# A change to a kernel

A Trainium2 kernel in Tile. Each change is traced through the code before it is run; then its result is given, and at the end why.

## The inputs

From the reference program:

~~~python
D_MODEL = 2048
BATCH = 1
SEQ = 256
DEPTH = 2
CTX_LEN = 256
GRID_W = 64
CHUNK = 128
EPS = 1e-6
A_HEADS = 4
A_DIM = 128
A_WIDTH = A_HEADS * A_DIM
B_HEADS = 8
B_KV_HEADS = 2
HEAD_DIM = 128
B_GROUP = B_HEADS // B_KV_HEADS
B_WIDTH = B_HEADS * HEAD_DIM
B_KV_WIDTH = B_KV_HEADS * HEAD_DIM
WINDOW = 128
ROPE_THETA = 10000.0
ROPE_FREQS = HEAD_DIM // 4
C_GROUPS = 4
C_DIM = 128
C_WIDTH = C_GROUPS * C_DIM
MIX_WIDTH = A_WIDTH + B_WIDTH + C_WIDTH
SPLIT_SIZES = (A_WIDTH, A_WIDTH, A_WIDTH, B_WIDTH, B_KV_WIDTH, B_KV_WIDTH, B_WIDTH, C_WIDTH, C_WIDTH)
IN_COLS = 3 * A_WIDTH + 2 * B_WIDTH + 2 * B_KV_WIDTH + 2 * C_WIDTH
NEG_INF = -1e30
kernel_name = "hybrid_gmlp_swa_fnet_diffusion_trunk"
_drawn_inputs = setup_inputs
def setup_inputs(seed: int = 0) -> dict:
    key = jax.random.key(seed)
    ks = jax.random.split(key, 20)
    nrm = jax.random.normal
    f32 = jnp.float32
    return {
        "x": nrm(ks[0], (BATCH, SEQ, D_MODEL), f32),
        "c": nrm(ks[1], (BATCH, D_MODEL), f32),
        "ctx": nrm(ks[2], (BATCH, CTX_LEN, D_MODEL), f32),
        "c_ctx": nrm(ks[3], (D_MODEL,), f32),
        "w_mod": nrm(ks[4], (DEPTH, D_MODEL, 3 * D_MODEL), f32) * D_MODEL ** -0.5,
        "b_mod": nrm(ks[5], (DEPTH, 3 * D_MODEL), f32) * 0.01,
        "g_pre": 1.0 + 0.01 * nrm(ks[6], (DEPTH, D_MODEL), f32),
        "g_post": 1.0 + 0.01 * nrm(ks[7], (DEPTH, D_MODEL), f32),
        "w_in": nrm(ks[8], (DEPTH, D_MODEL, IN_COLS), f32) * D_MODEL ** -0.5,
        "w_out": nrm(ks[9], (DEPTH, MIX_WIDTH, D_MODEL), f32) * MIX_WIDTH ** -0.5,
        "g_sgu": 1.0 + 0.01 * nrm(ks[10], (DEPTH, A_WIDTH), f32),
        "w_sgu": nrm(ks[11], (DEPTH, A_HEADS, CHUNK, CHUNK), f32) * CHUNK ** -0.5,
        "b_sgu": nrm(ks[12], (DEPTH, A_HEADS, CHUNK), f32) * 0.01,
        "sink": nrm(ks[13], (DEPTH, B_HEADS), f32) * 0.5,
        "w_fourier": nrm(ks[14], (DEPTH, C_GROUPS, C_DIM, C_DIM), f32) * C_DIM ** -0.5,
        "b_fourier": nrm(ks[15], (DEPTH, C_GROUPS, C_DIM), f32) * 0.01,
    }
def setup_inputs(seed=0):
    import zlib
    import numpy as np
    out = dict(_drawn_inputs(seed))
    spreads = {}
    factors = {'b_mod': 3.051,
     'g_pre': 5.301,
     'g_post': 7.411,
     'g_sgu': 8.0,
     'b_sgu': 8.0,
     'sink': 8.0,
     'b_fourier': 8.0}
    for name, (base, spread) in spreads.items():
        noise = np.random.default_rng([zlib.crc32(name.encode()), seed]).standard_normal(out[name].shape)
        drawn = base * np.exp(spread * noise) if base else spread * noise
        out[name] = __import__('jax').numpy.asarray(drawn.astype(out[name].dtype))
    for name, factor in factors.items():
        out[name] = (out[name] * factor).astype(out[name].dtype)
    return out
~~~

## The kernel

This version passes the check below. Parts that the changes do not touch are left out, as marked.

~~~python
from contextlib import ExitStack
import concourse.bass as bass
import concourse.tile as tile
from concourse import mybir
from concourse._compat import with_exitstack
F32 = mybir.dt.float32
F32R = mybir.dt.float32r
BF16 = mybir.dt.bfloat16
AF = mybir.ActivationFunctionType
ALU = mybir.AluOpType
P = 128
D = 2048
KT = D // P
S = 256
T = 2 * S
EPS = 1e-6
SCALE = 128 ** -0.5
NEG = -1e30
ORDER = [0, 1, 2, 3, 12, 13, 14, 15, 4, 5, 6, 7, 8, 9, 10, 11]
PAIRS, ALONE = [0], list(range(KT))
COL = dict(au=0, av=512, ag=1024, q=1536, k=2560, v=2816, bg=3072, cx=4096, cg=4608)
def units():
    u = []
    u += [("av", COL["av"], 512, 4 * i, 4) for i in range(4)]
    u += [("au01", COL["au"], 256, 8 * i, 8) for i in range(2)]
    u += [(f"au{h}", COL["au"] + 128 * h, 128, 0, 16) for h in (2, 3)]
    u += [(f"cx{h}", COL["cx"] + 128 * h, 128, 0, 16) for h in range(4)]
    u += [(f"ag{h}", COL["ag"] + 128 * h, 128, 0, 16) for h in range(4)]
    u += [(f"cg{h}", COL["cg"] + 128 * h, 128, 0, 16) for h in range(4)]
    u += [(f"k{h}", COL["k"] + 128 * h, 128, 0, 16) for h in range(2)]
    u += [("v", COL["v"], 256, 8 * i, 8) for i in range(2)]
    u += [(f"q{h}", COL["q"] + 128 * h, 128, 0, 16) for h in range(8)]
    u += [(f"bg{h}", COL["bg"] + 128 * h, 128, 0, 16) for h in range(8)]
    return u
UNITS = units()
UIDX = {}
for _i, _u in enumerate(UNITS):
    UIDX.setdefault(_u[0], []).append(_i)
CONST = [("ident", 128), ("sel", 2), ("selq", 32), ("cos", 256), ("sin", 256), ("cc", 128), ("sc", 128),
         ("m0", 128), ("ct", 256), ("nst", 256)]
COFF, _o = {}, 0
for _n, _w in CONST:
    COFF[_n] = (_o, _w)
    _o += _w
NCONST = _o
NFIRST = 162
NKEEP = COFF["m0"][0]
VEC = [("bmod", 48), ("gpre", 16), ("gpost", 16), ("gsgu", 4), ("bf", 4)]
VOFF, _o = {}, 0
for _n, _w in VEC:
    VOFF[_n] = (_o, _w)
    _o += _w
NVEC = _o
@with_exitstack
def trunk_kernel(ctx: ExitStack, tc: tile.TileContext, xT, xhalf, cT, wss, wsl, wmod, win, wout0, wout1, const, vec, rows,
                 wmat, bs, sink, out):
    nc = tc.nc
    V, A, G, PE, DMA = nc.vector, nc.scalar, nc.gpsimd, nc.tensor, nc.sync
    pool = ctx.enter_context(tc.tile_pool(name="sb", bufs=1))
    psum = ctx.enter_context(tc.tile_pool(name="ps", bufs=1, space=bass.MemoryType.PSUM))
    W2K = 7
    cnt = [0]
    def sb(shape, dt, tag, bufs=1):
        cnt[0] += 1
        return pool.tile(shape, dt, tag=tag, bufs=bufs, name=f"{tag}_{cnt[0]}")
    def w2k(shape, dt=F32):
        return sb(shape, dt, "w2k", W2K)
    def mm_ps(name="mm"):
        cnt[0] += 1
        return psum.tile([P, 512], F32, tag="mm", bufs=6, name=f"ps_{name}_{cnt[0]}")
    def ms_ps(name="ms"):
        cnt[0] += 1
        return psum.tile([P, 512], F32, tag="ms", bufs=2, name=f"ps_{name}_{cnt[0]}")
    yo = [sb([P, T], F32, f"yo{k}") for k in range(KT)]
    ct = sb([P, KT, 2], F32, "ct")
    vecs = sb([P, 2, NVEC], F32, "vecs")
    cst = sb([P, NKEEP - P], F32, "cst")
    ones = sb([P, P], F32, "ones")
    V.memset(ones, 1.0)
    mhalf8 = sb([P, 8], F32, "mhalf")
    mhalf = mhalf8[:, 0:4]
    V.memset(mhalf, -0.5)
    zero8 = sb([P, 8], F32, "zero8")
    V.memset(zero8, 0.0)
    zero4 = zero8[:, 0:4]
    msx = mhalf8[:, 4:6]
    cs = sb([P, KT, 2], F32, "cs")
    cpad = sb([P, KT, 32], F32, "kt0")
    V.memset(cpad, 0.0)
    unit = sb([P, 4, 2, 16], F32, "red", 2).rearrange("p (u a) b c -> p u (a b c)", u=2)[:, :, 0:32]
    V.memset(unit, 0.0)
    for i in range(2):
        V.memset(unit[:, i, i:i + 1], 1.0)
    class low:
        def __init__(self, n):
            self.n = n
        def __enter__(self):
            self.p = tc.cur_priority
            tc.cur_priority = self.p + self.n
        def __exit__(self, *a):
            tc.cur_priority = self.p
    def cc(name):
        o, w = COFF[name]
        return cst[:, o - P:o - P + w]
    def vc(l, name):
        o, w = VOFF[name]
        return vecs[:, l, o:o + w]
    identr = sb([P, P], F32R, "identr")
    ident = identr.bitcast(F32)
    gs = [sb([P, KT, 2], F32, f"gs{l}") for l in range(2)]
    sh = [sb([P, KT, 2], F32, f"sh{l}") for l in range(2)]
    gg0 = sb([P, KT, 2], F32, "gg0")
    g1 = []
    def mod_cols(l, cb, ps8):
        what, j0 = cb // 4, (cb % 4) * 4
        b = vc(l, "bmod")[:, cb * 4:cb * 4 + 4].unsqueeze(2).to_broadcast([P, 4, 2])
        sl = slice(j0, j0 + 4)
        if what == 0:
            V.tensor_tensor(out=sh[l][:, sl], in0=ps8, in1=b, op=ALU.add)
        else:
            dst = (gs[l] if what == 1 else gg0)[:, sl]
            g = vc(l, "gpre" if what == 1 else "gpost")[:, sl].unsqueeze(2).to_broadcast([P, 4, 2])
            V.scalar_tensor_tensor(out=dst, in0=ps8, scalar=1.0 if what == 1 else 0.0, in1=b,
                                   op0=ALU.add, op1=ALU.add)
            V.tensor_tensor(out=dst, in0=dst, in1=g, op=ALU.mult)
    class Mod:
        N = 2 * P
        def __init__(self, k):
            self.k, self.done, self.ps = k, 0, None
        def load(self):
            k, self.w = self.k, []
            for kg in range(4):
                odd = ("hh14 hl14", "hh15 hl15") if k < 8 else ("yo0 yo1", "yo2 yo3")
                tags = (("mraw", "mraw", "macc", "vv"), ("mg", "mgl") + odd)[k % 2][kg].split()
                step = 4 // len(tags)
                for kk, tag in zip(range(0, 4, step), tags):
                    w = sb([P, step, self.N], F32, tag, 2 if tag == "mraw" else 1)
                    DMA.dma_start(w, wsl[ALONE.index(k), kg][:, kk:kk + step])
                    self.w += [w[:, i] for i in range(step)]
        def rounds(self, n=4):
            if self.ps is None:
                self.ps = ms_ps("mod")
            for kg in range(self.done, self.done + n):
                for kk in range(4):
                    PE.matmul(self.ps[32 * kk:32 * kk + 32, 0:self.N], cpad[:, kg * 4 + kk], self.w[kg * 4 + kk],
                              start=kg == 0, stop=kg == 3, tile_position=(0, 32 * kk))
            self.done += n
        def turn(self):
            self.r = w2k([P, self.N])
            V.transpose(self.r, self.ps[:, 0:self.N])
        def cols(self):
            ps = ms_ps("modc")
            rv = self.r.rearrange("p (j q c) -> p j q c", q=4, c=32)
            for q in range(4):
                PE.matmul(ps[32 * q:32 * q + 32, 0:4], cc("selq"), rv[:, :, q, 0:2], start=True, stop=True,
                          tile_position=(0, 32 * q))
            mod_k(self.k, ps[:, 0:4].rearrange("p (j s) -> p j s", s=2))
    def mod_k(k, v):
        bm = vc(0, "bmod")
        V.scalar_tensor_tensor(out=gs[0][:, k], in0=v[:, 0], scalar=1.0, in1=bm[:, 16 + k:17 + k].to_broadcast([P, 2]),
                               op0=ALU.add, op1=ALU.add)
        V.tensor_tensor(out=gs[0][:, k], in0=gs[0][:, k], in1=vc(0, "gpre")[:, k:k + 1].to_broadcast([P, 2]),
                        op=ALU.mult)
        V.tensor_tensor(out=sh[0][:, k], in0=v[:, 1], in1=bm[:, k:k + 1].to_broadcast([P, 2]), op=ALU.add)
    class Aside(Mod):
        def __init__(self, k):
            super().__init__(k)
            self.w, self.E = [], G if k in POOLED else V
            self.acc = sb([P, 2, self.N], F32, SUMS[k])
        def load_piece(self):
            i = len(self.w)
            self.w.append(sb([P, 2, self.N], F32, RING[self.k].split()[i]))
            DMA.dma_start(self.w[i], wsl[ALONE.index(self.k), i // 2][:, i % 2 * 2:i % 2 * 2 + 2])
        def step(self, i):
            for kk in range(2 * i, 2 * i + 2 if i < PARTS else 0):
                for s in range(2):
                    if kk == 0:
                        self.E.tensor_scalar(out=self.acc[:, s], in0=self.w[i][:, kk % 2], scalar1=cs[:, kk, s:s + 1],
                                             scalar2=None, op0=ALU.mult)
                    else:
                        self.E.scalar_tensor_tensor(out=self.acc[:, s], in0=self.w[i][:, kk % 2],
                                                    scalar=cs[:, kk, s:s + 1], in1=self.acc[:, s],
                                                    op0=ALU.mult, op1=ALU.add)
        def rounds(self, n=4):
            self.done += n
            if self.done == 4:
                self.ps = ms_ps("mod")
                todo = [(cpad[:, kk], self.w[kk // 2][:, kk % 2]) for kk in range(2 * PARTS, KT)]
                todo += [(unit[:, s], self.acc[:, s]) for s in range(2)]
                for i, (st, mv) in enumerate(todo):
                    c = slice(32 * (i % 4), 32 * (i % 4) + 32)
                    PE.matmul(self.ps[c, 0:self.N], st, mv, start=i < 4, stop=i >= len(todo) - 4,
                              tile_position=(0, 32 * (i % 4)))
    def mod_dve(l, cb, red):
        acc = sb([P, 2, 512], F32, "macc")
        for kg in range(4):
            for kk in range(4):
                if kk % 2 == 0:
                    w = sb([P, 2, 512], F32, "mraw", 2)
                    DMA.dma_start(w, wmod[(cb - 8) if l == 0 else 4 + cb, kg][:, kk:kk + 2])
                for s in range(2):
                    c = cs[:, kg * 4 + kk, s:s + 1]
                    if kg == 0 and kk == 0:
                        V.tensor_scalar(out=acc[:, s], in0=w[:, kk % 2], scalar1=c, scalar2=None, op0=ALU.mult)
                    else:
                        V.scalar_tensor_tensor(out=acc[:, s], in0=w[:, kk % 2], scalar=c, in1=acc[:, s],
                                               op0=ALU.mult, op1=ALU.add)
                if kk % 2 and (kg < 3 or kk < 3):
                    yield
        t = sb([P, 2, 512], F32, "mraw", 2)
        for s in range(2):
            V.transpose(t[:, s], acc[:, s])
            V.tensor_reduce(out=red[:, s], in_=t[:, s].rearrange("p (b j) -> p b j", j=32),
                            axis=mybir.AxisListType.X, op=ALU.add)
        yield
    def mod_four(l, cbs):
        red = sb([P, 4, 2, 16], F32, "red", 2)
        for i, cb in enumerate(cbs):
            yield from mod_dve(l, cb, red[:, i])
        later.add(mod_end(l, cbs, red), 45.0)
    def mod_end(l, cbs, red):
        ps = ms_ps("modc")
        for q in range(4):
            PE.matmul(ps[32 * q:32 * q + 32, 0:32], cc("selq"),
                      red.rearrange("p c s (j q) -> p c s j q", q=4)[:, :, :, :, q], start=True, stop=True,
                      tile_position=(0, 32 * q))
        for i, cb in enumerate(cbs):
            mod_cols(l, cb, ps[:, 8 * i:8 * i + 8].rearrange("p (s j) -> p j s", s=2))
        yield 0.0
    def mod_gate1():
        for c, tag in enumerate(("ctrh", "ctrl", "nstrh", "nstrl")):
            acc = sb([P, 512], F32, tag)
            for kk in range(KT):
                if kk % 2 == 0:
                    w = sb([P, 2, 512], F32, "mraw", 2)
                    DMA.dma_start(w, wmod[12 + c, kk // 4][:, kk % 4:kk % 4 + 2])
                if kk == 0:
                    V.tensor_scalar(out=acc, in0=w[:, 0], scalar1=cs[:, 0, 0:1], scalar2=None, op0=ALU.mult)
                else:
                    V.scalar_tensor_tensor(out=acc, in0=w[:, kk % 2], scalar=cs[:, kk, 0:1], in1=acc,
                                           op0=ALU.mult, op1=ALU.add)
                if kk % 2 and kk < KT - 1:
                    yield
            g1.append(acc)
            yield
    def gate1(c):
        r = [sb([P, 512], F32, tag) for tag in ("ws", "bsb")]
        for i in range(2):
            DMA.dma_start(r[i], rows[None, i, c * 512:(c + 1) * 512].to_broadcast([P, 512]))
        parts = split_into(w2k([P, 512], F32R), w2k([P, 512], F32R), g1[c])
        yield YG
        ps = ms_ps("gate")
        for i, t in enumerate(parts):
            PE.matmul(ps, state["ones"], t, start=i == 0, stop=i == 1)
        V.tensor_tensor(out=g1[c], in0=r[0], in1=ps, op=ALU.add)
        V.tensor_tensor(out=g1[c], in0=g1[c], in1=r[1], op=ALU.mult)
        yield 0.0
    def mod_rest():
        yield from mod_four(0, range(8, 12))
        yield from mod_four(1, range(4, 8))
        yield from mod_four(1, range(0, 4))
        while "acc" not in state:
            yield
        yield from mod_gate1()
    state = {"ctx": [], "phase": "", "owed": 0.0}
    mods = mod_rest()
    LAG = 400
    YF = [5.0, 2.8], [6.6, 6.4]
    RATE = dict(au0=2, cx0=2.2, ag0=2.2, cg0=2.2, k0=2, v0=2, q0=1.8, bg0=2.2, out0=2.8,
                k1=2.5, v1=2.5, q1=1, bg1=0.3, out1=1.4)
    NEAR = [0] * 14 + [1, 2, 3]
    LOADS = [1, 1, 1, 2, 1, 1, 1, 1, 1, 0, 2, 0, 1, 1, 1, 0]
    SPLITS = [1, 1, 1, 2, 0, 1, 1, 1, 1, 1, 0, 2, 0, 1, 1, 1]
    ASIDE = {10: {5: 2, 6: 2, 7: 2, 8: 2},
             15: {9: 2, 10: 2, 11: 1, 12: 2, 13: 1}}
    POOLED, PARTS = (9, 13), 7
    RING = {9: "hh12 hl12 hl10 hh13 hh12 hl12 hl10 hh13", 10: "ctrl nstrl kt1 ws bsb hh11 hl11 ctrl",
            13: "yo4 yo5 yo6 yo7 yo4 yo5 yo6 yo7", 15: "yo8 nstrl kt1 ws bsb yo9 yo10 yo11"}
    SUMS = {9: "hh10", 10: "ctrh", 13: "hl13", 15: "nstrh"}
    LOWC = 60
    YT = 3.0
    GATES = {2: 0, 14: 1}, {14: 2}, {12: 3}, {}
    YG = 6.5
    WARM = 4
    YH = 2.0
    NX, LATE = 4, 12
    YX, YC, YE = [2.4, 1.4, 1.8], 1.5, 5.0
    YQ, YA, YB = [5.5, 6.0], [10.0, 8.6], [3.8, 4.0]
    def pace():
        state["owed"] += RATE.get(state["phase"], 0.0) / 2
        while state["owed"] >= 1:
            state["owed"] -= 1
            with low(LAG), tc.issue_after(W.last.ins):
                next(mods, None)
    class Later:
        def __init__(self):
            self.now, self.tasks = 0.0, []
        def add(self, gen, delay=0.0):
            self.tasks.append([self.now + delay, gen])
        def step(self, t):
            d = next(t[1], None)
            if d is None:
                self.tasks.remove(t)
            else:
                t[0] = max(t[0], self.now) + d
        def tick(self, dt):
            self.now += dt
            for t in list(self.tasks):
                if t[0] <= self.now:
                    self.step(t)
        def flush(self):
            while self.tasks:
                self.step(min(self.tasks, key=lambda t: t[0]))
    later = Later()
    HELD, EARLY = 2, 2
    OUT = list(range(8, KT)) + list(range(8))
    NHI, NLO, NRAW = 4, 4, 3
    TAIL = [(("hl0 hl1", 1), ("hl2 hl3", 1)), (("hl4 hl5", 1), ("hl6 hl7", 1)),
            (("mraw", 2), ("mraw", 2)), (("macc", 1), ("ws bsb", 1)),
            (("yo8 yo9", 1), ("yo10 yo11", 1)), (("yo12 yo13", 1), ("yo14 yo15", 1))]
    TAILRAW = ["hl8 hl9", "hl10 hl11", "hl12 hl13", "hl14 hl15"]
    AU2 = [(("hh12 hl12", 1), ("hh13 hl13", 1)), (("yo4 yo5", 1), ("yo6 yo7", 1))]
    BACK = 8
    class Stream:
        AHEAD = 3
        def __init__(self):
            self.src, self.out, self.pos, self.stop = [], [], 0, 0
            self.raws = []
            self.place, self.behind, self.twin = {}, {}, set()
            for l in range(2):
                def half(name, i, h):
                    return win[l, UIDX[name][i], h]
                for i in range(2):
                    a = [half("av", 2 * i, 0), half("au01", i, 0), half("av", 2 * i, 1),
                         half("av", 2 * i + 1, 0), half("au01", i, 1), half("av", 2 * i + 1, 1)]
                    if l == 0:
                        a.insert(3 - i, half("au2", 0, i))
                        self.place[len(self.src) + 3 - i] = AU2[i]
                    self.src += a
                for i, u in enumerate(UNITS):
                    if u[0] not in ("av", "au01") + ("au2",) * (l == 0):
                        if u[0] == "v":
                            self.twin.update((len(self.src), len(self.src) + 1))
                        self.src += [win[l, i, 0], win[l, i, 1]]
                if l == 0:
                    self.src += [wout0[j, i] for j in OUT for i in range(2)]
                else:
                    self.src += [wout1[c, i] for c in range(4) for i in range(8)]
                if l == 0:
                    n = len(self.src) - 2 * HELD
                    self.place[n] = (("mraw", 2), ("mraw", 2))
                    self.place[n + 1] = (("macc", 1), ("mg", 1))
            for i, tags in enumerate(TAIL):
                self.place[len(self.src) - len(TAIL) + i] = tags
            self.raw_place = {len(self.src) - len(TAILRAW) + i: tags for i, tags in enumerate(TAILRAW)}
        def load(self):
            n = len(self.raws)
            if n in self.raw_place:
                r = [sb([P, 512], F32, tag) for tag in self.raw_place[n].split()]
                for i, t in enumerate(r):
                    DMA.dma_start(t, self.src[n][:, i * 512:(i + 1) * 512])
            else:
                r = sb([P, 1024], F32, "raw", NRAW)
                DMA.dma_start(r, self.src[n])
            self.raws.append(r)
        def emitting(self, cut=1024):
            if len(self.raws) == len(self.out):
                self.load()
            n = len(self.out)
            r = self.raws[n]
            if n in self.twin:
                yield from self.twins(r)
                return
            tags = self.place.get(n, (("whi", NHI), ("wlo", NLO)))
            hi, lo = ([sb([P, 1024 // len(t[0].split())], F32R, tag, t[1]) for tag in t[0].split()] for t in tags)
            self.out.append((hi, lo))
            cut = min(cut, 1024 // max(len(hi), len(lo), len(r) if isinstance(r, list) else 1))
            for i in range(0, 1024, cut):
                c = slice(i, i + cut)
                ph, pl = part((hi, lo), c)
                rc, _ = part((r, r), c)
                with ExitStack() as after:
                    for i in self.behind.get(n, ()):
                        after.enter_context(tc.issue_after(i.ins))
                    A.copy(ph, rc)
                yield
                self.last = V.tensor_tensor(out=pl, in0=rc, in1=ph.bitcast(F32), op=ALU.subtract)
                yield
        def twins(self, r):
            self.out.append([sb([P, 2, 2, 256], F32R, tag, n) for tag, n in (("whi", NHI), ("wlo", NLO))])
            for i, t in enumerate(self.out[-1]):
                rc = r[:, i * 512:(i + 1) * 512].rearrange("p (k c) -> p k c", c=256)
                A.copy(t[:, :, 0], rc)
                yield
                self.last = V.tensor_tensor(out=t[:, :, 1], in0=rc, in1=t[:, :, 0].bitcast(F32), op=ALU.subtract)
                yield
        def emit(self):
            for _ in self.emitting():
                pass
        def fetch(self):
            while len(self.out) < min(self.pos + 1 + (NEAR[self.pos] if self.pos < len(NEAR) else self.AHEAD), self.stop or len(self.src)):
                self.emit()
        def next(self):
            self.fetch()
            pace()
            self.pos += 1
            return self.out[self.pos - 1]
    W = Stream()
    def mm3(ps, st, mv, start, stop):
        PE.matmul(ps, st[0], mv[0], start=start, stop=False)
        PE.matmul(ps, st[0], mv[1], start=False, stop=False)
        PE.matmul(ps, st[1], mv[0], start=False, stop=stop)
    def part(w, c):
        def of(t):
            if not isinstance(t, list):
                return t[:, c]
            n = t[0].shape[-1]
            return t[c.start // n][:, c.start % n:c.start % n + c.stop - c.start]
        return of(w[0]), of(w[1])
    split = {}
    def split_into(hi, lo, src):
        A.copy(hi, src)
        V.tensor_tensor(out=lo, in0=src, in1=hi.bitcast(F32), op=ALU.subtract)
        return hi, lo
    def split_of(src, tag):
        n = src.shape[-1]
        return split_into(sb([P, n], F32R, tag + "h"), sb([P, n], F32R, tag + "l"), src)
    def rstd_cols(sums, n, dim):
        t = sb([P, 4], F32, "rs_a", 2)
        V.tensor_scalar(out=t[:, :n], in0=sums, scalar1=1.0 / dim, scalar2=EPS, op0=ALU.mult, op1=ALU.add)
        r = sb([P, 4], F32, "rs_b", 2)
        G.tensor_tensor(out=r[:, :n], in0=t[:, :n], in1=mhalf[:, :n], op=ALU.pow)
        return r
    def col_sums(ps, q, n, start=True, stop=True):
        if start:
            PE.matmul(ps[:, 0:n], ones, zero4[:, 0:n], start=True, stop=False)
        for j in range(n):
            PE.matmul(ps[:, j:j + 1], q[:, j * P:(j + 1) * P], ones[:, 0:1], start=False, stop=stop and j == n - 1)
    wz = sb([P, T], BF16, "join", 2)
    def warm(ps, n):
        for _ in range(n):
            PE.matmul(ps, wz[:, 0:P], wz, start=True, stop=True)
    def bcast(r, n):
        ps = ms_ps("rb")
        for j in range(n):
            PE.matmul(ps[:, j * P:(j + 1) * P], r[:, j:j + 1].to_broadcast([P, P]), ident, start=True, stop=True)
        return ps
    hh = [None] * KT
    hl = [None] * KT
    def new_h(k):
        hh[k] = sb([P, T], F32R, f"hh{k}")
        hl[k] = sb([P, T], F32R, f"hl{k}")
    def h_of(l, k, sl):
        if l == 0:
            return hh[k][:, sl], hl[k][:, sl]
        s, a = sl.start // S, sl.start % S
        t, b = (hh, hl)[s][k], a + sl.stop - sl.start
        return t[:, a:b], t[:, S + a:S + b]
    def make_h(l, k, rb, streams, between=()):
        if streams[0] == 0:
            new_h(k)
        t = w2k([P, T])
        for s in streams:
            sl = slice(s * S, (s + 1) * S)
            rsl = slice((s - streams[0]) * S, (s - streams[0] + 1) * S)
            V.scalar_tensor_tensor(out=t[:, sl], in0=yo[k][:, sl], scalar=gs[l][:, k, s:s + 1],
                                   in1=rb[:, rsl], op0=ALU.mult, op1=ALU.mult)
        for s in streams:
            sl = slice(s * S, (s + 1) * S)
            first = A.activation(h_of(l, k, sl)[0], t[:, sl], AF.Identity, bias=sh[l][:, k, s:s + 1])
        next(iter(between), None)
        for s in streams:
            sl = slice(s * S, (s + 1) * S)
            hi, lo = h_of(l, k, sl)
            last = V.scalar_tensor_tensor(out=lo, in0=t[:, sl], scalar=sh[l][:, k, s:s + 1],
                                          in1=hi.bitcast(F32), op0=ALU.add, op1=ALU.subtract)
        return first, last
    def add_sq(acc, src, sl, first):
        if first:
            A.activation(acc[:, sl], src, AF.Square)
        else:
            q = w2k([P, T])
            A.activation(q[:, sl], src, AF.Square)
            V.tensor_tensor(out=acc[:, sl], in0=acc[:, sl], in1=q[:, sl], op=ALU.add)
    FULL, LAT, CTX = slice(0, T), slice(0, S), slice(S, T)
    PASS = 0.648 / T
    def tunit(n, sl=None):
        sl = slice(0, n) if sl is None else sl
        ps = mm_ps("t")
        for k in range(KT):
            if k % 8 == 0:
                w = W.next()
            c = slice((k % 8) * P, (k % 8 + 1) * P)
            mm3(ps[:, sl], part(w, c), (hh[k][:, sl], hl[k][:, sl]), k == 0, k == KT - 1)
            later.tick(PASS * n)
        return ps
    def mm2(ps, w, h, k):
        PE.matmul(ps, w[0], h, start=k == 0, stop=False)
        PE.matmul(ps[:, 0:S], w[1], h[:, 0:S], start=False, stop=k == KT - 1)
    def joined(ps):
        t = sb([P, S], F32, "join", 2)
        A.copy(t, ps[:, S:T])
        V.tensor_tensor(out=t, in0=t, in1=ps[:, 0:S], op=ALU.add)
        return t
    def tunit1(streams):
        pss = [mm_ps("t") for _ in streams]
        for k in range(KT):
            if k % 8 == 0:
                w = W.next()
            for s, ps in zip(streams, pss):
                mm2(ps, part(w, slice((k % 8) * P, (k % 8 + 1) * P)), (hh, hl)[s][k], k)
                later.tick(PASS * S)
        return [joined(ps) for ps in pss]
    def hold_unit(ws, sl):
        ps = mm_ps("t")
        for k in range(KT):
            c = slice((k % 8) * P, (k % 8 + 1) * P)
            mm3(ps[:, sl], part(ws[k // 8], c), (hh[k][:, sl], hl[k][:, sl]), k == 0, k == KT - 1)
            later.tick(PASS * (sl.stop - sl.start))
        return ps
    blocks = [(k, 2) for k in range(0, 8, 2)] + [(k, 1) for k in range(8, KT)]
    def layer(l):
# ... lines 523 to 536 left out
        def take(k, which=(0,)):
            for i in which:
                if k % (2, 4, 8)[i] == 0:
                    ws_[i] = W.next()
        def start_av(k, ts):
            avw = ws_[0]
            c = slice((k % 2) * 512, (k % 2 + 1) * 512)
            for t in ts:
                sl = slice(t * P, (t + 1) * P)
                mm3(av[t], h_of(l, k, sl), part(avw, c), k == 0, k == KT - 1)
        def start_au(k, heads=(0, 1, 2)):
            for j in heads[:3 - l]:
                if j == 2:
                    c, auw = slice((k % 8) * P, (k % 8 + 1) * P), ws_[2]
                else:
                    c, auw = slice((k % 4) * 256 + j * P, (k % 4) * 256 + (j + 1) * P), ws_[1]
                if last:
                    mm2(au[j], part(auw, c), hh[k], k)
                else:
                    mm3(au[j], part(auw, c), (hh[k], hl[k]), k == 0, k == KT - 1)
            later.tick(PASS * 512 * nt + PASS * n * 2)
        def some(ps, st, mv, which, start=False):
            for a, b in which:
                PE.matmul(ps, st[a], mv[b], start=start and (a, b) == (0, 0), stop=False)
        def first_av(k, ts, which):
            for t in ts:
                some(av[t], h_of(0, k, slice(t * P, (t + 1) * P)), part(ws_[0], slice((k % 2) * 512, (k % 2 + 1) * 512)),
                     which, k == 0)
        def first_au(k, which):
            for j in range(2):
                some(au[j], part(ws_[1], slice((k % 4) * 256 + j * P, (k % 4) * 256 + (j + 1) * P)), (hh[k], hl[k]),
                     which, k == 0)
        if l == 0:
            mod = {}
            for k in range(KT):
                def splits(n):
                    for _ in range(n):
                        W.emit()
                def next_h():
                    if k + 1 < KT:
                        make_h(0, k + 1, rb0, [0, 1])
                if k % 2 == 0:
                    take(k)
                if k + 1 < KT and k + 1 not in ASIDE:
                    mod[k + 1] = Mod(k + 1)
                    mod[k + 1].load()
                for _ in range(LOADS[k]):
                    W.load()
                for j, beside in ASIDE.items():
                    if k + 1 == min(beside):
                        mod[j] = Aside(j)
                    for _ in range(beside.get(k + 1, 0)):
                        mod[j].load_piece()
                def beside():
                    for j in ASIDE:
                        if k in ASIDE[j]:
                            n = sum(ASIDE[j][i] for i in ASIDE[j] if i < k)
                            for i in range(n, n + ASIDE[j][k]):
                                mod[j].step(i)
                m = mod.get(k + 1)
# ... lines 597 to 678 left out
        if l == 0:
# ... lines 680 to 682 left out
            with low(LOWC):
                for name in ("m0", "ct", "nst"):
# ... lines 685 to 687 left out
                    if w == P:
                        split[name] = sb([P, 2, P], BF16, f"{name}r")
                        raw0 = raw
                        A.copy(split[name][:, 0], raw)
                    else:
                        split[name] = split_of(raw, f"{name}r")
        ws = sb([P, 4, P], F32, "ws")
        DMA.dma_start(ws, wmat[l, 0])
        wf = w2k([P, 4, P])
        DMA.dma_start(wf, wmat[l, 1])
        bsb = sb([P, 4, P], F32, "bsb")
        DMA.dma_start(bsb, bs[l][None].to_broadcast([P, 4, P]))
        skb = sb([P, 8], F32, "skb")
        DMA.dma_start(skb, sink[l][None].to_broadcast([P, 8]))
        nskb = sb([P, 8], F32, "nskb")
        V.tensor_scalar(out=nskb, in0=skb, scalar1=-1.0, scalar2=None, op0=ALU.mult)
        def turn_mask():
            ps = ms_ps("mask")
            PE.transpose(ps[:, 0:P], raw0, ident)
            A.copy(split["m0"][:, 1], ps[:, 0:P])
            yield 0.0
        def branch_a():
# ... lines 710 to 721 left out
            for h in range(4):
                ps = ms_ps("mix")
                for t in range(nt):
                    PE.matmul(ps[:, t * P:(t + 1) * P], vt[t][:, h * P:(h + 1) * P], ws[:, h], start=True, stop=True)
                m = w2k([P, nt, P])
                V.scalar_tensor_tensor(out=m, in0=ps[:, 0:n].rearrange("p (t q) -> p t q", q=P),
                                       scalar=vc(l, "gsgu")[:, h:h + 1],
                                       in1=bsb[:, h].unsqueeze(1).to_broadcast([P, nt, P]),
                                       op0=ALU.mult, op1=ALU.add)
                V.tensor_tensor(out=ytmp(h), in0=ytmp(h), in1=m.rearrange("p t q -> p (t q)"), op=ALU.mult)
# ... lines 732 to 737 left out
        def fourier_mats():
            for j in range(2):
                ps = ms_ps("mg")
                mm3(ps, csp[j], wfp, True, True)
                split_into(mg[0][:, :, j], mg[1][:, :, j], ps.rearrange("p (g d) -> p g d", d=P))
            yield 0.0
        def fourier(g, ps):
# ... lines 745 to 755 left out
            for s in range(n // S):
# ... lines 757 to 765 left out
                for j, nm in enumerate(("ct", "nst")):
                    mm3(zs, [m[:, j] for m in a1], split[nm], j == 0, j == 1)
            A.activation(ytmp(12 + g), z[:, 0:n], AF.Identity, bias=vc(l, "bf")[:, g:g + 1])
        def rope(hi, lo, ps, ctx=None):
# ... lines 770 to 785 left out
        def attention(h, ps):
# ... lines 787 to 791 left out
            for b in range(2):
                s = mm_ps("sc")
                mm3(s, part(q, slice(b * P, (b + 1) * P)), kt[g], True, True)
                edge = s[:, (1 - b) * P:(2 - b) * P]
                V.tensor_tensor(out=edge, in0=edge, in1=split["m0"][:, b], op=ALU.add)
                sc.append((s, T))
                V.tensor_reduce(out=mx[:, b:b + 1], in_=s, axis=mybir.AxisListType.X, op=ALU.max)
# ... lines 799 to 813 left out
            for i, (s, w) in enumerate(sc):
                p = w2k([P, T])
                for b in range(T // w):
                    c = i + b
                    A.activation(p[:, b * w:(b + 1) * w], s[:, b * w:(b + 1) * w], AF.Exp, scale=SCALE,
                                 bias=nm[:, c:c + 1], accum_out=den[:, c:c + 1])
                prob.append(p)
            V.tensor_tensor(out=den[:, :nt], in0=den[:, :nt], in1=es[:, :nt], op=ALU.add)
            V.reciprocal(den[:, :nt], den[:, :nt])
            for i, (s, w) in enumerate(sc):
                for b in range(T // w):
                    c = i + b
                    A.activation(prob[i][:, b * w:(b + 1) * w], prob[i][:, b * w:(b + 1) * w], AF.Copy,
                                 scale=den[:, c:c + 1])
            yield YA[l]
            o, pts = None, []
            def pv(half):
                for j in range(2):
                    kk = 2 * half + j
                    dst, kv = (o[:, LAT], kk) if half < 2 else (o[:, CTX], 2 + j)
                    mm3(dst, part(vv, slice(kv * 256 + g * P, kv * 256 + (g + 1) * P)),
                        part(pts[half], slice(j * S, (j + 1) * S)), kk in (0, 4), kk in (3, 5))
            halves = 2 if last else 3
            for half in range(halves):
                tp = ms_ps("tp")
                for j in range(2):
                    for b in range(2):
                        kk = 2 * half + j
                        src = prob[b][:, kk * P:(kk + 1) * P] if half < 2 else \
                            prob[2][:, b * S + j * P:b * S + (j + 1) * P]
                        PE.transpose(tp[:, (2 * j + b) * P:(2 * j + b + 1) * P], src, ident)
# ... lines 845 to 852 left out
        def gate(k, ps):
            assert not last or k < 4 or k in state["ctx"]
            th = w2k([P, n])
            A.activation(th, ps[:, 0:n], AF.Tanh, scale=0.5)
            V.scalar_tensor_tensor(out=th, in0=th, scalar=1.0, in1=ps[:, 0:n], op0=ALU.add, op1=ALU.mult)
            V.scalar_tensor_tensor(out=ysl(k), in0=th, scalar=0.5, in1=ysl(k) if 4 <= k < 12 else ytmp(k), op0=ALU.mult, op1=ALU.mult)
# ... lines 859 to 886 left out
        for j in range(2):
            pss = tunit1([0, 1]) if last else [tunit(T)]
            kt.append((sb([P, T], F32R, f"kt{j}"), sb([P, T], F32R, ("ws", "bsb")[j])))
            rope(*kt[j], *pss)
        state["phase"] = f"v{l}"
# ... lines 892 to 923 left out
    def o_evac(j, ps, o, acc, streams, first, cross=None):
        for s in streams:
            sl = slice(s * S, (s + 1) * S)
            A.activation(o[:, sl], ps[:, sl], AF.Copy, scale=gg0[:, j, s:s + 1])
        sl = slice(streams[0] * S, (streams[-1] + 1) * S)
        add_sq(acc, ps[:, sl], sl, first)
        if cross is not None:
            q = cross if first else w2k([P, T])
            V.tensor_tensor(out=q[:, 0:S], in0=o[:, LAT], in1=x0s[j // 4][:, j % 4], op=ALU.mult)
            A.activation(q[:, S:T], o[:, LAT], AF.Square)
            if not first:
                V.tensor_tensor(out=cross, in0=cross, in1=q, op=ALU.add)
    x0s = {}
    def load_x0(g):
        x0s[g] = sb([P, 4, S], F32, ("mgl", "vv")[g % 2])
        DMA.dma_start(x0s[g], xhalf[0, g])
    def out_proj():
        acc = sb([P, T], F32, "acc")
        cross = sb([P, T], F32, "kt1")
        state["phase"] = "out0"
        groups = [OUT[i] // 4 for i in range(0, KT, 4)]
# ... lines 945 to 972 left out
    def finish():
        x1 = {}
        def turn():
            for j, tag in enumerate(("vv", "mg", "mgl", "kt0 kt1")):
                tag = tag.split()
                tl = [sb([P, 2 // len(tag), 512], F32, t) for t in tag]
                for t in range(2):
                    x1[j, t] = tl[0][:, t] if len(tl) == 1 else tl[t][:, 0]
                    ps = ms_ps("x1")
                    for i in range(4):
                        PE.transpose(ps[:, i * P:(i + 1) * P], yo[4 * j + i][:, t * P:(t + 1) * P], ident)
                    A.copy(x1[j, t], ps)
                    yield YT
# ... lines 986 to 992 left out
        def products(c, k, t, ps):
            ts = slice(t * P, (t + 1) * P)
            mm3(ps, h_of(1, k, ts), part(w[k // 2], slice((k % 2) * 512, (k % 2 + 1) * 512)),
                k == 0, k == KT - 1)
        zeros = sb([P, T], BF16, "join", 2)
        V.memset(zeros, 0.0)
        def evac(c, t, ps):
            gy[c, t] = sb([P, 512], F32, f"yo{2 * c + t}")
            A.activation(w2k([P, 512]), ps, AF.Square, accum_out=sums[:, t, c:c + 1])
            if c < 3:
                V.tensor_tensor(out=gy[c, t], in0=ps, in1=g1[c], op=ALU.mult)
            if c == 2:
                V.tensor_reduce(out=tot[:, t:t + 1], in_=sums[:, t, 0:3], axis=mybir.AxisListType.X, op=ALU.add)
                V.tensor_scalar(out=tot[:, t:t + 1], in0=tot[:, t:t + 1], scalar1=1.0 / D, scalar2=EPS,
                                op0=ALU.mult, op1=ALU.add)
        def close(t, ps):
# ... lines 1009 to 1014 left out
            if t:
                diag = w2k([P, P])
                A.activation(diag, ident, AF.Copy, scale=r)
                idle = mm_ps("idle")
                x1p = [ms_ps("x1") for _ in half]
# ... lines 1020 to 1053 left out
    def rms_of(s, acc, wait):
        ps = ms_ps("rs")
        col_sums(ps, acc, 2)
        r = rstd_cols(ps[:, 0:2], 2, D)
        yield wait
        return bcast(r, 2)[:, 0:S]
# ... lines 1060 to 1067 left out
        V.tensor_scalar(out=m[:, 0:2], in0=ps[:, 2:4], scalar1=2.0 / D, scalar2=None, op0=ALU.mult)
        V.tensor_scalar(out=m[:, 2:4], in0=ps[:, 4:6], scalar1=1.0 / D, scalar2=None, op0=ALU.mult)
        for i, (x, op) in enumerate(((r[:, 0:2], ALU.mult), (m[:, 0:2], ALU.add), (r[:, 0:2], ALU.mult), (msx, ALU.add))):
            V.tensor_tensor(out=u[:, 0:2], in0=u[:, 0:2] if i else m[:, 2:4], in1=x, op=op)
        V.tensor_scalar(out=u[:, 0:2], in0=u[:, 0:2], scalar1=EPS, scalar2=None, op0=ALU.max)
        r1 = sb([P, 4], F32, "rs_b", 2)
        G.tensor_tensor(out=r1[:, 0:2], in0=u[:, 0:2], in1=mhalf[:, 0:2], op=ALU.pow)
# ... lines 1075 to 1084 left out
    def x1_of(k):
        o = yo[k][:, LAT]
        V.tensor_tensor(out=o, in0=o, in1=state["r0"], op=ALU.mult)
        if k < 4:
            V.tensor_tensor(out=o, in0=o, in1=x0s[0][:, k], op=ALU.add)
        else:
            G.dma_start(o, xhalf[0, k // 4][:, k % 4], accum_op=ALU.add)
# ... lines 1092 to 1117 left out
    LOWB = 100
    def lowered(gen):
        while True:
            with low(LOWB):
                d = next(gen, None)
            if d is None:
                return
            yield d
    def after_start(l):
        if l == 1:
            later.add(lowered(boundary_ctx(state["acc"])))
    EN = mybir.EngineType
    first_stage = ExitStack()
    with tc.manual_schedule(engines={EN.PE}):
# ... lines 1132 to 1138 left out
        V.memset(wz, 0.0)
        A.activation(cs, ct, AF.Silu)
        V.tensor_copy(cpad[:, :, 0:2], cs)
        sq, idle = mm_ps("rs2"), mm_ps("idle")
        for k in range(KT):
# ... lines 1144 to 1162 left out
        V.tensor_scalar(out=msx, in0=ps[:, 0:2], scalar1=1.0 / D, scalar2=EPS, op0=ALU.mult, op1=ALU.add)
# ... lines 1164 to 1166 left out
        rb0 = sb([P, T], F32, "acc")
# ... lines 1168 to 1203 left out
def kernel(x, c, ctx, c_ctx, w_mod, b_mod, g_pre, g_post, w_in, w_out, g_sgu, w_sgu, b_sgu, sink,
# ... lines 1205 to 1210 left out
    A = np.ascontiguousarray
# ... lines 1212 to 1241 left out
    for name, a in arrays.items():
        ins[f"in_{name}_dram"] = a
        args.append(nc.dram_tensor(f"in_{name}_dram", a.shape, _mybir.dt.from_np(a.dtype), kind="ExternalInput").ap())
    args.append(nc.dram_tensor("out_0_dram", (S, D), _mybir.dt.from_np(np.dtype("float32")),
# ... lines 1246 to 1252 left out
~~~

## The check

Each version is built for the chip and then run in the instruction-level simulator with its race detector on. The run must end, and the outputs must be finite and agree with the reference within bounds. A version can fail by a data race, a semaphore race, a deadlock, NaN or inf, wrong values, a read of memory that it has not written, or a refusal by the build. The simulator fills memory that was never written with NaN and refuses most reads of bytes that still belong to an earlier tile. Tile gives a tile its slot at its first write; tiles of one tag take their slots in the order in which the code first writes them, while other ready work may be reordered; a deadlock over slots is found when the kernel is built.

## Change 1, to the kernel above

~~~diff
--- before.py
+++ after.py
@@ -165,22 +165,29 @@
     class Aside(Mod):
         def __init__(self, k):
             super().__init__(k)
-            self.w, self.E = [], G if k in POOLED else V
-            self.acc = sb([P, 2, self.N], F32, SUMS[k])
+            self.w = []
         def load_piece(self):
             i = len(self.w)
             self.w.append(sb([P, 2, self.N], F32, RING[self.k].split()[i]))
             DMA.dma_start(self.w[i], wsl[ALONE.index(self.k), i // 2][:, i % 2 * 2:i % 2 * 2 + 2])
         def step(self, i):
+            if i == 0:
+                self.acc = sb([P, 2, self.N], F32, SUMS[self.k])
             for kk in range(2 * i, 2 * i + 2 if i < PARTS else 0):
+                w, c = self.w[i][:, kk % 2], cs[:, kk]
+                if self.k in TERMS:
+                    t = sb([P, 2, self.N], F32, TERMS[self.k].split()[kk % 2]) if kk else self.acc
+                    for s in range(2):
+                        A.activation(t[:, s], w, AF.Copy, scale=c[:, s:s + 1])
+                    if kk:
+                        G.tensor_tensor(out=self.acc, in0=self.acc, in1=t, op=ALU.add)
+                    continue
                 for s in range(2):
                     if kk == 0:
-                        self.E.tensor_scalar(out=self.acc[:, s], in0=self.w[i][:, kk % 2], scalar1=cs[:, kk, s:s + 1],
-                                             scalar2=None, op0=ALU.mult)
+                        V.tensor_scalar(out=self.acc[:, s], in0=w, scalar1=c[:, s:s + 1], scalar2=None, op0=ALU.mult)
                     else:
-                        self.E.scalar_tensor_tensor(out=self.acc[:, s], in0=self.w[i][:, kk % 2],
-                                                    scalar=cs[:, kk, s:s + 1], in1=self.acc[:, s],
-                                                    op0=ALU.mult, op1=ALU.add)
+                        V.scalar_tensor_tensor(out=self.acc[:, s], in0=w, scalar=c[:, s:s + 1], in1=self.acc[:, s],
+                                               op0=ALU.mult, op1=ALU.add)
         def rounds(self, n=4):
             self.done += n
             if self.done == 4:
@@ -271,12 +278,13 @@
     NEAR = [0] * 14 + [1, 2, 3]
     LOADS = [1, 1, 1, 2, 1, 1, 1, 1, 1, 0, 2, 0, 1, 1, 1, 0]
     SPLITS = [1, 1, 1, 2, 0, 1, 1, 1, 1, 1, 0, 2, 0, 1, 1, 1]
-    ASIDE = {10: {5: 2, 6: 2, 7: 2, 8: 2},
+    ASIDE = {9: {4: 2, 5: 2, 6: 2, 7: 2}, 10: {5: 2, 6: 2, 7: 2, 8: 2}, 13: {8: 2, 9: 2, 10: 2, 11: 2},
              15: {9: 2, 10: 2, 11: 1, 12: 2, 13: 1}}
-    POOLED, PARTS = (9, 13), 7
-    RING = {9: "hh12 hl12 hl10 hh13 hh12 hl12 hl10 hh13", 10: "ctrl nstrl kt1 ws bsb hh11 hl11 ctrl",
-            13: "yo4 yo5 yo6 yo7 yo4 yo5 yo6 yo7", 15: "yo8 nstrl kt1 ws bsb yo9 yo10 yo11"}
-    SUMS = {9: "hh10", 10: "ctrh", 13: "hl13", 15: "nstrh"}
+    PARTS = 7
+    RING = {9: "hh9 hl9 hh10 hl10 hh9 hl9 hh10 hl10", 10: "ctrl nstrl kt1 ws bsb hh11 hl11 ctrl",
+            13: "hh14 hl14 hh15 hl15 hh14 hl14 hh15 hl15", 15: "yo8 nstrl kt1 ws bsb kt1 yo10 yo11"}
+    TERMS = {9: "yo2 yo3", 13: "hh13 yo9"}
+    SUMS = {9: "yo0", 10: "ctrh", 13: "hl13", 15: "nstrh"}
     LOWC = 60
     YT = 3.0
     GATES = {2: 0, 14: 1}, {14: 2}, {12: 3}, {}
~~~

### Trace

1. Hunks in the diff's order.
- `Aside.__init__`: drops `self.E` and the early `self.acc`.
- `Aside.step`: creates `self.acc` under `SUMS[self.k]` at `i == 0`. It adds a path for `self.k in TERMS`, in which ScalarE writes products to a term tile and GpSimd adds them into `acc`. The other columns stay on VectorE.
- `ASIDE`: adds columns 9 and 13, which previously went through `Mod`.
- Constants: `POOLED` goes; `RING` changes for 9, 13 and 15; `TERMS` is new; `SUMS[9]` becomes `yo0`. No PSUM tag and no semaphore written by hand changes.

2. Are all pieces loaded before use? Column 9 has `{4: 2, 5: 2, 6: 2, 7: 2}`. The object is made when `k + 1 == 4`, so at k=3, and pieces 0,1 load there; 2,3 load at k=4, 4,5 at k=5 and 6,7 at k=6. `beside()` steps 0,1 at k=4, 2,3 at k=5, 4,5 at k=6 and 6,7 at k=7. Column 13 is the same pattern: loads at k=7..10, steps at k=8..11. Each gets 8 pieces, matching the 8 names in its `RING`. `step(7)` runs `range(14, 0)`, which is empty; k-tiles 14 and 15 reach the sum through `self.w[7]` in `rounds`. The PE list is 2 + 2 = 4 entries, each with start and stop in its own column strip, as before.

3. Does `rounds` find `acc`? `self.acc` now exists only after `step(0)`. That is k=4 for column 9, 5 for 10, 8 for 13 and 9 for 15. The printed `m = mod.get(k + 1)` takes them up at k=8, 9, 12 and 14. The lines that call `beside()` and `rounds` are left out; the printed schedule leaves at least one iteration between the last step and `m`.

4. Ring of column 9, `hh9 hl9 hh10 hl10` twice. Each piece is [P, 2, 256] F32, 2048 bytes per partition, equal to `hh9` as [P, 512] F32R.
- Pieces 4,5 reuse hh9/hl9 at k=5, after steps 0,1 at k=4.
- Pieces 6,7 reuse hh10/hl10 at k=6, after steps 2,3 at k=5.
- `new_h(9)` comes from `make_h(0, k + 1)` at k=8; the last users of hh9/hl9, pieces 4,5, are read at k=6.
- Piece 7 in hl10 is read by the matmuls for column 9, and `new_h(10)` follows at k=9.
Every new tile follows its predecessor's last reader in program order, so no slot cycle arises here.

5. Ring of column 13, `hh14 hl14 hh15 hl15`. `Mod.load` uses those four tags for odd k below 8, last for Mod(7), loaded at k=6 for `m` of that iteration. Column 13's pieces 0,1 come at k=7. Even if Mod(7)'s matmuls run late, the DMA just waits for the release, and those matmuls need nothing of column 13. `make_h(0, 14)` is traced at k=13 and 15 at k=14, after the matmul of piece 7 for column 13. Closed.

6. `yo0`, `yo2`, `yo3` for column 9. These slots first hold the input `yo[0]`, `yo[2]`, `yo[3]`, and `make_h(0, k)` reads them up to k=2. The first new write is at k=4. The next user is Mod(11), whose odd tags for k ≥ 8 are `("yo0 yo1", "yo2 yo3")`, loaded at k=10. Column 9's sum is consumed for `m` at k=8, its terms by k=7. Mod(9) and Mod(13) no longer exist, so no third claim remains.

7. Does `yo9` for column 13 come too early? `step(0)` at k=8 writes kk=1 to `TERMS[13].split()[1]`, that is yo9. The input `yo[9]` is read by `make_h(0, 9)`, also at k=8, and whether `beside()` precedes `next_h()` is left out. If it precedes, the ScalarE write waits until the old tile is released by the VectorE read. That read needs `gs[0][:, 9]`, which comes from column 9 and not from column 13. Neither order gives a cycle, and the release guards the bytes.

8. `hh13` and `hl13` for column 13. `AU2[0]` puts the first half of the au2 weights there, for k=0..7. The new sum takes hl13 and the term kk=2 takes hh13, both at k=8. A late au2 matmul delays the write and depends on nothing of column 13. Terms end at kk=13 in step 6 (k=11); `acc` is read by the matmul for column 13; `make_h(0, 13)` needs `gs[0][:, 13]` from that result, so hh13/hl13 are first written by `new_h` users afterwards.

9. Column 15 replaces yo9 by a second `kt1`. Loads: pieces 0,1 at k=8, 2,3 at k=9, 4 at k=10, 5,6 at k=11, 7 at k=12. Piece 2 in kt1 is read in step 2 at k=10, piece 5 arrives at k=11 and is read at k=12. Column 10's kt1 piece is read at k=6, before k=9. This also frees yo9 for column 13, whose terms would otherwise have shared it.

10. Arithmetic and operands.
- kk=0: `t` is `self.acc`, so ScalarE initialises both s halves; nothing is added onto unwritten bytes.
- kk=1: both halves of the term are written by the s loop before `G.tensor_tensor` reads all of [P, 2, 256].
- kk=2..13 repeat this with fresh tiles, so a slot's next write waits for the previous add.
- `scale=c[:, s:s + 1]` is a [P, 1] SBUF operand. The Trainium skill says an ACTIVATE computes func(scale * in + bias) and takes per-partition pointers. `cs` is written by `A.activation(cs, ct, AF.Silu)` before the loop.
- The GpSimd add has all operands in SBUF; the skill bars that engine only from PSUM. Everything is fp32, so the sum over k-tiles 0..13 matches the old one to rounding.

11. Ordering between engines: could GpSimd add a half-written term? Tile tracks the ScalarE writes, the GpSimd read and the later PE read of `acc`, and supplies their waits. Consecutive GpSimd adds touch the same partitions on the same core, so the skill's warning about one Q7 core reading another's partitions does not apply.

12. Leftover names: `POOLED` and `self.E` have no printed use left. `TERMS` is a local read at call time, after its definition. All reused slots keep 2048 bytes, so space does not grow.

13. Forecast: no fault follows from the printed lines. The riskiest new access is the yo9 term at k=8 beside the last read of `yo[9]`; it closes on the slot release and on `make_h(0, 9)` depending on column 9 only. The remaining risk lies in the left-out calls of `beside()` and `rounds`. The version is expected to pass.

Verdict before the run: it passes the check (chance of passing: 83 in 100).

### Result

The version passed the check.

## Why change 1 passed

A near version was refused by the build:

~~~text
ValueError: I-674: Engine Pool is invalid for TensorScalarPtr instruction. Must be DVE. A scalar_tensor_tensor runs only on the Vector engine (DVE), and the compiler refuses the program. Use nc.vector.scalar_tensor_tensor
  line 1179, in trunk_kernel: layer(0)
  line 657, in layer: beside()
  line 596, in beside: mod[j].step(i)
  line 182, in step: self.E.scalar_tensor_tensor(out=self.acc[:, s], in0=self.w[i][:, kk % 2],
~~~

From that version to this one:

~~~diff
--- before.py
+++ after.py
@@ -166,5 +166,5 @@
         def __init__(self, k):
             super().__init__(k)
-            self.w, self.E = [], G if k in POOLED else V
+            self.w = []
         def load_piece(self):
             i = len(self.w)
@@ -175,12 +175,18 @@
                 self.acc = sb([P, 2, self.N], F32, SUMS[self.k])
             for kk in range(2 * i, 2 * i + 2 if i < PARTS else 0):
+                w, c = self.w[i][:, kk % 2], cs[:, kk]
+                if self.k in TERMS:
+                    t = sb([P, 2, self.N], F32, TERMS[self.k].split()[kk % 2]) if kk else self.acc
+                    for s in range(2):
+                        A.activation(t[:, s], w, AF.Copy, scale=c[:, s:s + 1])
+                    if kk:
+                        G.tensor_tensor(out=self.acc, in0=self.acc, in1=t, op=ALU.add)
+                    continue
                 for s in range(2):
                     if kk == 0:
-                        self.E.tensor_scalar(out=self.acc[:, s], in0=self.w[i][:, kk % 2], scalar1=cs[:, kk, s:s + 1],
-                                             scalar2=None, op0=ALU.mult)
+                        V.tensor_scalar(out=self.acc[:, s], in0=w, scalar1=c[:, s:s + 1], scalar2=None, op0=ALU.mult)
                     else:
-                        self.E.scalar_tensor_tensor(out=self.acc[:, s], in0=self.w[i][:, kk % 2],
-                                                    scalar=cs[:, kk, s:s + 1], in1=self.acc[:, s],
-                                                    op0=ALU.mult, op1=ALU.add)
+                        V.scalar_tensor_tensor(out=self.acc[:, s], in0=w, scalar=c[:, s:s + 1], in1=self.acc[:, s],
+                                               op0=ALU.mult, op1=ALU.add)
         def rounds(self, n=4):
             self.done += n
@@ -275,7 +281,8 @@
     ASIDE = {9: {4: 2, 5: 2, 6: 2, 7: 2}, 10: {5: 2, 6: 2, 7: 2, 8: 2}, 13: {8: 2, 9: 2, 10: 2, 11: 2},
              15: {9: 2, 10: 2, 11: 1, 12: 2, 13: 1}}
-    POOLED, PARTS = (9, 13), 7
+    PARTS = 7
     RING = {9: "hh9 hl9 hh10 hl10 hh9 hl9 hh10 hl10", 10: "ctrl nstrl kt1 ws bsb hh11 hl11 ctrl",
-            13: "hh14 hl14 hh15 hl15 hh14 hl14 hh15 hl15", 15: "yo8 nstrl kt1 ws bsb yo9 yo10 yo11"}
+            13: "hh14 hl14 hh15 hl15 hh14 hl14 hh15 hl15", 15: "yo8 nstrl kt1 ws bsb kt1 yo10 yo11"}
+    TERMS = {9: "yo2 yo3", 13: "hh13 yo9"}
     SUMS = {9: "yo0", 10: "ctrh", 13: "hl13", 15: "nstrh"}
     LOWC = 60
~~~

The place most likely to break is what GpSimd is asked to do for columns 9 and 13. In the starting kernel `self.E` was `G if k in POOLED else V`, but `ASIDE` held only 10 and 15, so the GpSimd branch never ran. This change makes 9 and 13 live.

The near version kept `self.E.scalar_tensor_tensor` for them, and the build answered "Engine Pool is invalid for TensorScalarPtr instruction. Must be DVE". That rule comes from the message.

This version splits each term. `A.activation(t[:, s], w, AF.Copy, scale=c[:, s:s + 1])` makes the product on ScalarE, and `G.tensor_tensor(out=self.acc, in0=self.acc, in1=t, op=ALU.add)` is the only Pool instruction left there. The GPSIMD page describes a TENSOR_TENSOR add on that engine, and the kernel already uses `G.tensor_tensor` with `ALU.pow`. All its operands are in SBUF.

For kk=0, `t` is `self.acc`, so both halves are written before any add reads them.

The term tiles fit by time. Column 9 takes yo0, yo2 and yo3 from k=4, after `make_h` read them by k=2. For column 13, yo9 may be rewritten at k=8 beside the read of `yo[9]`; Tile orders that on slot release. Column 15's second `kt1` keeps yo9 clear of it.

On a chip. No chip run of this version is shown, and a pass in the simulator leaves that open.

The trace in hindsight. The forecast was right. Step 10 decided it, by taking the add as legal on GpSimd in SBUF, but it never asked why `scalar_tensor_tensor` had to leave GpSimd, the fault of the near version.

Step 10, "bars that engine only from PSUM": true of the memories in the skill, but not enough to make an instruction legal there; the message also bars `scalar_tensor_tensor` on Pool.

Step 3, "at least one iteration between the last step and": for columns 9, 10 and 13 the last step is at k=7, 8 and 11 and `m` at k=8, 9 and 12, so none lies between.

Step 8, "first half of the au2 weights there": only the low parts; the high parts go to hh12 and hl12.

Steps 3 and 7 rested partly on left-out calls. The pass settles the order doubt of step 7 for this build.

To carry over. When a change makes a dormant engine choice live, check each opcode on that engine against what the builder accepts, as with `scalar_tensor_tensor` on GpSimd, besides checking that its operands are in SBUF.
